# A change to a kernel

A Trainium2 kernel in raw Bass. Each change is traced through the code before it is run; then its result is given, and at the end why.

## The inputs

From the reference program:

~~~python
D_MODEL = 1024
BATCH = 1
SEQ = 1024
DEPTH = 1
PLE_DIM = 256
D_POOL = D_MODEL // 2
POOL_WINDOWS = (2, 4, 8, 16)
N_POOL_GROUPS = len(POOL_WINDOWS)
POOL_GROUP_DIM = D_POOL // N_POOL_GROUPS
SB_HEADS = 8
SB_HEAD_DIM = 64
D_SB = SB_HEADS * SB_HEAD_DIM
Q_BLOCK = 128
D_FF = ((8 * D_MODEL // 3 + 255) // 256) * 256
D_IN = D_POOL + 3 * D_SB + 2 * D_MODEL
RMS_EPS = 1e-6
A_HEADS = 8
A_HEAD_DIM = 64
A_WIDTH = A_HEADS * A_HEAD_DIM
DECAY_LORA = 64
ICLR_LORA = 64
DECAY_SCALE = 0.6065306597
GN_EPS = 64e-5
B_HEADS = 8
QK_NOPE_DIM = 64
QK_ROPE_DIM = 32
V_HEAD_DIM = 64
Q_LORA_RANK = 256
KV_LORA_RANK = 128
B_WIDTH = B_HEADS * V_HEAD_DIM
ROPE_THETA = 10000.0
NORM_EPS = 1e-6
N_BRANCHES = 2
SHIFT_COLS = 3 * A_WIDTH + DECAY_LORA + ICLR_LORA
IN_COLS = SHIFT_COLS + A_WIDTH + Q_LORA_RANK + KV_LORA_RANK + QK_ROPE_DIM + B_WIDTH + N_BRANCHES * D_MODEL
_drawn_inputs = setup_inputs
def setup_inputs(seed=0):
    out = dict(first_inputs(seed))
    for name, value in second_inputs(seed + 1).items():
        if name != "x":
            out[name + "_2"] = value
    return out
def setup_inputs(seed=0):
    import zlib
    import numpy as np
    out = dict(_drawn_inputs(seed))
    spreads = {}
    factors = {'pool_scale': 3.754,
     'norm_ple': 8.0,
     'b_gate_2': 8.0,
     'k_k_2': 48.2,
     'gn_bias_2': 57.728,
     'g_q_2': 8.0,
     'g_kv_2': 7.702,
     'w0_2': 3.371,
     'w_decay_up_2': 6.325,
     'w_iclr_up_2': 2.88,
     'k_a_2': 8.0,
     'gn_gain_2': 8.0}
    for name, (base, spread) in spreads.items():
        noise = np.random.default_rng([zlib.crc32(name.encode()), seed]).standard_normal(out[name].shape)
        drawn = base * np.exp(spread * noise) if base else spread * noise
        out[name] = __import__('jax').numpy.asarray(drawn.astype(out[name].dtype))
    for name, factor in factors.items():
        out[name] = (out[name] * factor).astype(out[name].dtype)
    return out
~~~

## The kernel

This version passes the check below. Parts that the changes do not touch are left out, as marked.

~~~python
from contextlib import ExitStack
import numpy as np
import concourse.bass as bass
from concourse import mybir
F32 = mybir.dt.float32
F32R = mybir.dt.float32r
I32 = mybir.dt.int32
ACT = mybir.ActivationFunctionType
ALU = mybir.AluOpType
AX = mybir.AxisListType
P = 128
D = 1024
S = 1024
# ... lines 14 to 20 stand in the diff
PAIRS = 4
HD = 64
FF = 2816
FF_TILES = FF // P
# ... lines 25 to 28 left out
CH = 64
NC = HALF // CH
LEVELS = 5
ROPE = 32
# ... lines 33 to 46 left out
N_CONST = _at
# ... lines 48 to 55 left out
BLK = {"pool": 0}
TILE = {"pool": 0}
def _stage(name, after, blocks, tiles):
    BLK[name] = BLK[after] + blocks
    TILE[name] = TILE[after] + tiles
# ... lines 61 to 74 left out
    def sem(self, name):
        if name not in self.sems:
            self.sems[name] = self.ctx.enter_context(self.nc.semaphore(name))
        return self.sems[name]
    def at(self, name, offset, shape, dt=F32):
        return self.nc.alloc_sbuf_tensor_at(name, [P, *shape], dt, offset=offset)
def layout(nc, ctx):
    k = Core(nc, ctx)
    kb = 1024
    W = 16512
    K = W + 24 * kb
    H = K + 10 * kb
    X = H + 64 * kb
# ... lines 88 to 92 left out
    k.const = k.at("const", K, [N_CONST])
    k.vec = k.at("vec", V + 12 * kb, [N_VEC])
    k.one = k.at("one", V + 12 * kb + 4 * N_VEC, [1])
    k.h_hi = k.at("h_hi", H, [KT, S], F32R)
    k.h_lo = k.at("h_lo", H + 32 * kb, [KT, S], F32R)
    k.x = k.at("x_res", X, [KT, S])
    k.inv = k.at("inv", V, [S])
# ... lines 100 to 112 left out
    k.u_pad = k.at("u_pad", X, [16 + S])
    k.win = [k.at(f"win{n}", X + (n + 1) * 4160, [16 + S]) for n in range(2)]
    k.pooled = k.at("pooled", X + 3 * 4160, [S])
    k.ya_hi = k.at("ya_hi", C, [4, S], F32R)
    k.ya_lo = k.at("ya_lo", C + 16 * kb, [4, S], F32R)
    k.yb_hi = k.at("yb_hi", C + 32 * kb, [4, S], F32R)
    k.yb_lo = k.at("yb_lo", C + 48 * kb, [4, S], F32R)
# ... lines 120 to 127 stand in the diff
    k.merged = k.at("merged", X, [KT, S])
    k.x_again = k.at("x_again", C, [KT, S])
    k.hid_hi = k.at("hid_hi", C, [SUB, S], F32R)
    k.hid_lo = k.at("hid_lo", C + 32 * kb, [SUB, S], F32R)
# ... lines 132 to 134 left out
    k.cq_hi = k.at("cq_hi", X, [2, S], F32R)
    k.cq_lo = k.at("cq_lo", X + 8 * kb, [2, S], F32R)
# ... lines 137 to 147 left out
    k.mla_vt = k.at("mla_vt", V + 4 * kb, [S])
    k.mla_out = k.at("mla_out", C + 32 * kb, [4, S])
    k.mla_pt = k.at("mla_pt", V + 8 * kb, [2, HALF])
    k.latent = k.at("latent", C + 32 * kb, [3, S])
    k.latent_sq = k.at("latent_sq", C + 44 * kb, [3, S])
    k.latent_std = k.at("latent_std", C + 56 * kb, [2, S])
    k.pos = k.at("pos", V + 4 * kb, [S], I32)
    k.angle = k.at("angle", V + 8 * kb, [S])
    k.turns = k.at("turns", X + 16 * kb, [S])
    k.pe_raw = k.at("pe_raw", X + 20 * kb, [S])
    free = V + 12 * kb + 4 * N_VEC + 32
# ... lines 159 to 164 stand in the diff
    at = X + 3 * 4128
    k.rw_z = k.at("rw_z", at, [S])
    k.rw_sg = k.at("rw_sg", at + 4 * kb, [S])
    k.rw_b = k.at("rw_b", at + 8 * kb, [S])
    k.rw_kk = k.at("rw_kk", at + 12 * kb, [S])
    k.rw_centred = k.at("rw_centred", at + 16 * kb, [HALF])
# ... lines 171 to 182 left out
    at = C + 12 * kb
# ... lines 184 to 192 left out
    k.back = [k.at(f"back{n}", at, [S]) for n, at in enumerate([X + 4 * n * kb for n in (0, 1, 2, 5, 6)] + [C, C + 4 * kb])]
# ... lines 194 to 196 left out
    k.dps = nc.alloc_psum_tensor("dps", [P, 2, S], F32)
    k.aps = nc.alloc_psum_tensor("aps", [P, 4, HALF], F32)
    return k
def const(k, name, lo=0, hi=P):
    a, b = CONST[name]
    return k.const[lo:hi, a:b]
def vec(k, name, n):
    return k.vec[:, bass.ds(n + VEC[name], 1)] if not isinstance(n, int) else k.vec[:, VEC[name] + n:VEC[name] + n + 1]
def one(t, n):
    return t[:, n, :] if isinstance(n, int) else t[:, bass.ds(n, 1), :].rearrange("p a t -> p (a t)")
def dense(k, pe, blk, slot, sub, rhs_hi, rhs_lo, n_k, pair, use, done, rows=P, ready=None,
          first=True, last=True, freed=None):
    pe.wait_ge(k.sem("w_split"), blk + 1)
    if first:
        pe.wait_ge(k.sem(f"pair{pair}_out"), use + 1)
    for t in range(n_k):
        if ready is not None:
            pe.wait_ge(k.sem(ready[0]), ready[1] + t + 1)
        for n, (w, x) in enumerate(((k.w_hi, rhs_hi), (k.w_hi, rhs_lo), (k.w_lo, rhs_hi))):
            for h in range(2):
                mm = k.nc.tensor.matmul(k.dps[0:rows, pair, h * HALF:(h + 1) * HALF], w[:, slot, sub + t, 0:rows],
                                        x(t)[:, h * HALF:(h + 1) * HALF],
                                        start=first and t == 0 and n == 0, stop=last and t == n_k - 1 and n == 2)
        if freed is not None and t < n_k - 1:
            mm.then_inc(k.sem(freed), 1)
    if done is not None:
        mm.then_inc(k.sem(done), 1)
# ... lines 224 to 230 left out
        mm = k.nc.tensor.matmul(k.dps[:, pair, h * HALF:(h + 1) * HALF], w[:, slot, t, :], x[:, t, h * HALF:(h + 1) * HALF],
                                start=n < 2, stop=n >= 6 * KT - 2, skip_group_check=True)
# ... lines 233 to 237 left out
        mm = k.nc.tensor.matmul(k.aps[:, h, :], const(k, "mean"), k.sumsq[:, h * HALF:(h + 1) * HALF],
                                start=True, stop=True)
    mm.then_inc(k.sem("stat_done"), 1)
def fixed_wait(k, act):
    act.wait_ge(k.sem("vec_loaded"), 16)
def gain_of(k, gain, n):
    return k.gain_next[:, n:n + 1] if gain == "next" else vec(k, gain, n)
def split_act(k, act, n, gain=None, src=None):
    src = k.x if src is None else src
    scale = 1.0 if gain is None else gain_of(k, gain, n)
    if not isinstance(n, int):
        fixed_wait(k, act)
    k.nc.scalar.activation(one(k.h_hi, n), one(src, n), ACT.Copy, scale=scale).then_inc(k.sem("h_hi_done"), 1)
def split_dve(k, dve, fill, n, gain=None, src=None):
    src = k.x if src is None else src
    dve.wait_ge(k.sem("h_hi_done"), n + (KT * fill + 1))
    if gain is None:
        ins = k.nc.vector.tensor_tensor(one(k.h_lo, n), one(src, n), one(k.h_hi, n).bitcast(F32), ALU.subtract)
    else:
        ins = k.nc.vector.scalar_tensor_tensor(one(k.h_lo, n), one(src, n), gain_of(k, gain, n),
                                               one(k.h_hi, n).bitcast(F32), ALU.mult, ALU.subtract)
    ins.then_inc(k.sem("h_lo_done"), 1)
def square_wait(k, act, norm, n):
    act.wait_ge(k.sem("sumsq_done"), n + (KT * norm + 1))
def square_act(k, act, norm, n, sq, waited=False):
    if not waited:
        square_wait(k, act, norm, n)
    if not isinstance(n, int) and not waited:
        fixed_wait(k, act)
    k.nc.scalar.activation(sq, one(k.x, n), ACT.Square).then_inc(k.sem("sq_done"), 1)
# ... lines 268 to 272 left out
def sumsq_dve(k, dve, norm, n, sq):
    dve.wait_ge(k.sem("sumsq_done"), n + (KT * norm + 2))
    dve.wait_ge(k.sem("sq_done"), n + (KT * norm + 1))
    k.nc.vector.tensor_tensor(k.sumsq[:, :], k.sumsq[:, :], sq, ALU.add).then_inc(k.sem("sumsq_done"), 1)
# ... lines 277 to 280 left out
def inv_dve(k, dve, norm):
    dve.wait_ge(k.sem("std_done"), norm + 1)
    k.nc.vector.reciprocal(k.inv[:, :], k.std[:, :]).then_inc(k.sem("inv_done"), 1)
    dve.wait_ge(k.sem("inv_done"), norm + 1)
def rows(x):
    return lambda t: x[:, t, :]
def entry_act(k, act, x_t):
    for q in range(4):
        act.dma_start(k.x[:, 2 * q:2 * q + 2, :], x_t[:, 2 * q:2 * q + 2, :]).then_inc(k.sem(f"x_loaded{q}"), 16)
    act.wait_ge(k.sem("vec_loaded"), 16)
    for n in range(KT):
        if n % 2 == 0:
            act.wait_ge(k.sem(f"x_loaded{n // 2}"), 16)
# ... lines 294 to 299 stand in the diff
    for n in range(KT):
        split_dve(k, dve, 0, n, "norm_mix")
        sumsq_dve(k, dve, 0, n, k.sq[n % 2][:, :])
    inv_dve(k, dve, 0)
def pool_pe(k, pe):
    for g in range(POOL_GROUPS):
        dense(k, pe, BLK["pool"] + g, g % 2, 0, rows(k.h_hi), rows(k.h_lo), KT, g % 2, g // 2, "blk_done",
              ready=("h_lo_done", 0) if g == 0 else None)
        if g == 0:
            pe.wait_ge(k.sem("const_loaded"), 16)
            stat(k, pe, 0)
def pool_dve(k, dve):
    v = k.nc.vector
    dve.wait_ge(k.sem("const_loaded"), 16)
    v.memset(k.u_pad[:, 0:16], 0.0).then_inc(k.sem("u_zero"), 1)
    sums = 0
    for g, w in enumerate(WINDOWS):
        dve.wait_ge(k.sem("blk_done"), BLK["pool"] + g + 1)
# ... lines 318 to 320 left out
        v.tensor_tensor(k.u_pad[:, 16:], k.dps[:, g % 2, :], k.inv[:, :], ALU.mult).then_inc(k.sem(f"pair{g % 2}_out"), 1)
        dve.wait_ge(k.sem(f"pair{g % 2}_out"), g // 2 + 2)
        src, reach, step = k.u_pad, 1, 1
        while step < w:
            dst = k.win[0] if src is not k.win[0] else k.win[1]
            v.tensor_tensor(dst[:, reach:], src[:, reach:], src[:, reach - step:16 + S - step],
                            ALU.add).then_inc(k.sem("win_done"), 1)
# ... lines 328 to 334 left out
        v.tensor_tensor(k.pooled[:, 0:16], src[:, 16:32], k.const[:, a:a + 16], ALU.mult).then_inc(k.sem("head_done"), 1)
        v.scalar_tensor_tensor(k.pooled[:, 16:], src[:, 32:], 1.0 / w, k.u_pad[:, 32:], ALU.mult,
                               ALU.subtract).then_inc(k.sem("body_done"), 1)
        dve.wait_ge(k.sem("head_done"), g + 1)
        v.tensor_tensor(k.pooled[:, 0:16], k.pooled[:, 0:16], k.u_pad[:, 16:32], ALU.subtract).then_inc(k.sem("pooled_done"), 1)
        dve.wait_ge(k.sem("pool_hi_done"), g + 1)
        v.tensor_tensor(k.ya_lo[:, g, :], k.pooled[:, :], k.ya_hi[:, g, :].bitcast(F32),
                        ALU.subtract).then_inc(k.sem("pool_lo_done"), 1)
def pool_act(k, act):
    for g in range(POOL_GROUPS):
        act.wait_ge(k.sem("body_done"), g + 1)
        act.wait_ge(k.sem("pooled_done"), g + 1)
# ... lines 347 to 424 stand in the diff
    v.memset(k.sb_q[0][HD:P, :], 0.0)
# ... lines 426 to 496 stand in the diff
        for g in range(2):
            dense(k, pe, blk + g, (j + g) % 2, 0, rows(k.h_hi), rows(k.h_lo), KT, g, use[g], "blk_done")
    def branches(i, j):
        blk, use = i * 6 + (blk0 + 3 * j), [i * 4 + (use0[g] + 2 * j) for g in range(2)]
        dense(k, pe, blk + 2, j, 0, rows(k.ya_hi), rows(k.ya_lo), 4, 0, use[0] + 1, "branch_a_done")
        dense(k, pe, blk + 2, j, 4, rows(k.yb_hi), rows(k.yb_lo), 4, 1, use[1] + 1, "blk_done")
    if ready is None:
# ... lines 504 to 513 left out
def merge_dve(k, dve, blk0, use0):
    v = k.nc.vector
    def gates(i, j):
        blk = i * 6 + (blk0 + 3 * j)
        for g in range(2):
            dve.wait_ge(k.sem("blk_done"), blk + (g + 1))
            v.tensor_tensor(k.tmp[g][:, :], k.dps[:, g, :], k.inv[:, :], ALU.mult).then_inc(k.sem(f"pair{g}_out"), 1)
    def branches(i, j):
        n, blk, use = i * 2 + j, i * 6 + (blk0 + 3 * j), [i * 4 + (use0[g] + 2 * j) for g in range(2)]
        dve.wait_ge(k.sem("branch_a_done"), i * 2 + (j + 1))
        dve.wait_ge(k.sem("gate_done"), i * 4 + (2 * j + 1))
        v.tensor_tensor(one(k.merged, n), k.dps[:, 0, :], k.tmp0[:, :], ALU.mult).then_inc(k.sem("pair0_out"), 1)
        dve.wait_ge(k.sem("blk_done"), blk + 3)
        dve.wait_ge(k.sem("gate_done"), i * 4 + (2 * j + 2))
        v.tensor_tensor(k.tmp1[:, :], k.dps[:, 1, :], k.tmp1[:, :], ALU.mult).then_inc(k.sem("pair1_out"), 1)
        dve.wait_ge(k.sem("pair0_out"), use[0] + 3)
        dve.wait_ge(k.sem("pair1_out"), use[1] + 3)
        v.tensor_tensor(one(k.merged, n), one(k.merged, n), k.tmp1[:, :], ALU.add).then_inc(k.sem("merged_done"), 1)
# ... lines 532 to 543 left out
def merge_act(k, act, use0, bias):
    with act.Fori(0, KT // 2) as i:
        for j in range(2):
            for g in range(2):
                act.wait_ge(k.sem(f"pair{g}_out"), i * 4 + (use0[g] + 2 * j + 2))
                if bias is not None:
                    fixed_wait(k, act)
# ... lines 551 to 553 left out
    act.wait_ge(k.sem("blk_done"), blk_end)
# ... lines 555 to 570 left out
def out_dve(k, dve):
# ... lines 572 to 574 left out
    def add(i, j):
        n = i * 2 + j
        dve.wait_ge(k.sem("blk_done"), i * 2 + (BLK["out"] + j + 1))
# ... lines 578 to 592 left out
    act.wait_ge(k.sem("blk_done"), BLK["out"])
# ... lines 594 to 604 left out
    act.wait_ge(k.sem("blk_done"), BLK["ffn"])
    act.wait_ge(k.sem("pair1_out"), KT // 2 + TILE["out"] // 2 + 1)
# ... lines 607 to 609 left out
def ffn_places():
    before, blk, tile = 0, BLK["ffn"], TILE["ffn"]
    for c, n in enumerate(FF_CHUNKS):
        yield c, n, before, blk, tile, blk + 2 * n, tile + 2 * n
        before, blk, tile = before + n, blk + 2 * n + KT, tile + 2 * n + KT
def ffn_pe(k, pe):
    for c, n_f, before, blk, tile, blk_d, tile_d in ffn_places():
        def gate(i, ready=None):
            dense(k, pe, i * 2 + blk, 0, 0, rows(k.h_hi), rows(k.h_lo), KT, 0, i + tile // 2, "blk_done", ready=ready)
        def up(i):
            dense(k, pe, i * 2 + (blk + 1), 1, 0, rows(k.h_hi), rows(k.h_lo), KT, 1, i + tile // 2, "blk_done")
# ... lines 621 to 629 left out
                dense(k, pe, i * 2 + (blk_d + j), j, 0, rows(k.hid_hi), rows(k.hid_lo), n_f, j, i + tile_d // 2, "blk_done",
                      ready=("hid_lo_done", before) if j == 0 else None)
def ffn_dve(k, dve):
    v = k.nc.vector
    for c, n_f, before, blk, tile, blk_d, tile_d in ffn_places():
        with dve.Fori(0, n_f) as i:
            dve.wait_ge(k.sem("blk_done"), i * 2 + (blk + 1))
            v.tensor_tensor(k.tmp0[:, :], k.dps[:, 0, :], k.inv[:, :], ALU.mult).then_inc(k.sem("pair0_out"), 1)
            dve.wait_ge(k.sem("blk_done"), i * 2 + (blk + 2))
            v.tensor_tensor(k.tmp1[:, :], k.dps[:, 1, :], k.inv[:, :], ALU.mult).then_inc(k.sem("pair1_out"), 1)
            dve.wait_ge(k.sem("silu_done"), i + (before + 1))
            dve.wait_ge(k.sem("pair1_out"), i + (tile // 2 + 2))
# ... lines 642 to 651 left out
                dve.wait_ge(k.sem("blk_done"), i * 2 + (blk_d + j + 1))
# ... lines 653 to 658 left out
    for c, n_f, before, blk, tile, blk_d, tile_d in ffn_places():
        with act.Fori(0, n_f) as i:
            act.wait_ge(k.sem("pair0_out"), i + (tile // 2 + 2))
# ... lines 662 to 675 left out
    b, use = BLK["ple"], TILE["ple"] // 2
# ... lines 677 to 688 left out
    b, use = BLK["ple"], TILE["ple"] // 2
# ... lines 690 to 698 left out
        dve.wait_ge(k.sem("blk_done"), b + GATE_AT[n] + 1)
        v.tensor_tensor(k.tmp[n % 2][:, :], k.dps[:, 0, :], k.inv[:, :], ALU.mult).then_inc(k.sem("pair0_out"), 1)
        dve.wait_ge(k.sem("ple_gate_done"), n + 1)
        dve.wait_ge(k.sem("pair1_out"), use + n + 2)
# ... lines 703 to 720 left out
    b, use = BLK["ple"], TILE["ple"] // 2
    act.wait_ge(k.sem("blk_done"), b)
# ... lines 723 to 731 left out
            act.wait_ge(k.sem("blk_done"), b + PROJ_AT[n // 4] + 1)
        if n >= 4:
            act.wait_ge(k.sem("ple_x_done"), n - 3)
        a.activation(k.p_proj[:, n % 4, :], k.dps[:, 1, :], ACT.Copy).then_inc(k.sem("pair1_out"), 1)
    def sigmoid(n):
        act.wait_ge(k.sem("pair0_out"), use + n + 2)
# ... lines 738 to 759 left out
    act.wait_ge(k.sem("blk_done"), BLK["mla"])
# ... lines 761 to 771 left out
        mm = k.nc.tensor.matmul(k.aps[:, 2 + h, :], const(k, "mean"), k.sumsq[:, h * HALF:(h + 1) * HALF], start=True, stop=True)
# ... lines 773 to 781 left out
def latent_pe(k, pe):
    b = BLK["mla"]
    mul = k.nc.tensor.matmul
# ... lines 785 to 792 left out
        mm = mul(k.aps[:, 2 + h, :], const(k, "mean"), k.latent_sq[:, 2, h * HALF:(h + 1) * HALF], start=True, stop=True)
# ... lines 794 to 796 left out
        mm = mul(k.aps[:, h, :], const(k, "rope_sum", HD, P), k.pe_raw[HD:P, h * HALF:(h + 1) * HALF], start=True, stop=True)
# ... lines 798 to 806 left out
def latent_dve(k, dve):
    v = k.nc.vector
    r = CONST["rope"][0]
    col = lambda n: k.const[:, r + n:r + n + 1]
# ... lines 811 to 826 left out
    dve.wait_ge(k.sem("blk_done"), BLK["mla"] + 1)
    v.tensor_tensor(k.pe_raw[HD:P, :], k.dps[HD:P, 0, :], k.inv[HD:P, :], ALU.mult).then_inc(k.sem("pair0_out"), 1)
    angle(3, 8)
    def take(n, pair, use):
        dve.wait_ge(k.sem("blk_done"), BLK["mla"] + n + 2)
        v.tensor_tensor(k.latent[:, (n + 2) % 3, :], k.dps[:, pair, :], k.inv[:, :], ALU.mult).then_inc(k.sem(f"pair{pair}_out"), 1)
    def low(n, out, gain, at):
        dve.wait_ge(k.sem("latent_hi_done"), n)
        hi, lo = (k.ckv_hi, k.ckv_lo) if gain == "g_kv" else (k.cq_hi, k.cq_lo)
# ... lines 836 to 841 left out
    dve.wait_ge(k.sem("pair0_out"), LATENT_USE + 2)
# ... lines 843 to 855 left out
def latent_act(k, act, std_t):
# ... lines 857 to 860 left out
    def latent(n, pair, use, hi, gain, at):
        act.wait_ge(k.sem(f"pair{pair}_out"), use + 2)
        a.activation(k.latent_sq[:, n, :], k.latent[:, n, :], ACT.Square).then_inc(k.sem("latent_sq_done"), 1)
        a.activation(hi[:, at, :], k.latent[:, n, :], ACT.Copy, scale=vec(k, gain, at)).then_inc(k.sem("latent_hi_done"), 1)
    def root(n, bank, width):
        act.wait_ge(k.sem("latent_stat_done"), n + 1)
        a.activation(k.latent_std[:, n, :], k.aps[:, bank:bank + 2, :].rearrange("p a b -> p (a b)"), ACT.Sqrt, bias=EPS,
                     scale=D / width).then_inc(k.sem("latent_std_done"), 1)
# ... lines 869 to 872 left out
    a.activation(k.mla_k[HD:P, :], k.aps[HD:P, 0:2, :].rearrange("p a b -> p (a b)"), ACT.Copy).then_inc(k.sem("pe_key_done"), 1)
# ... lines 874 to 878 left out
GROUPS = [(b, g, min(4, b + 1 - g)) for b in range(KT) for g in range(0, b + 1, 4)]
# ... lines 880 to 892 left out
def mla_gate_dve(k, dve, i):
    dve.wait_ge(k.sem("blk_done"), mla_block(i))
    k.nc.vector.tensor_tensor(one(k.mla_gate, i), k.dps[:, 0, :], k.inv[:, :], ALU.mult).then_inc(k.sem("pair0_out"), 1)
# ... lines 896 to 901 left out
def mla_pair_pe(k, pe, i, end):
    mul, ident = k.nc.tensor.matmul, const(k, "ident")
    for h in range(2):
        def scores(b):
            n = i * 16 + (8 * h + b + 1)
            r = b % 2
            if b >= 2:
                pe.wait_ge(k.sem("mla_exp_done"), n - 2)
            for lo in range(0, (b + 1) * P, HALF):
                hi = min(lo + HALF, (b + 1) * P)
# ... lines 912 to 918 stand in the diff
            c = i * 2 * N_GROUPS + (N_GROUPS * h + g)
            pe.wait_ge(k.sem("mla_exp_done"), i * 16 + (8 * h + b + 1))
            if g:
                pe.wait_ge(k.sem("mla_pt_done"), c)
            for t in range(n):
                mm = k.nc.tensor.transpose(k.dps[:, 1, t * P:(t + 1) * P], k.mla_p[:, b % 2, (first + t) * P:(first + t + 1) * P], ident)
            mm.then_inc(k.sem("mla_t_done"), 1)
        def values(g):
            b, first, n = GROUPS[g]
            pe.wait_ge(k.sem("mla_pt_done"), i * 2 * N_GROUPS + (N_GROUPS * h + g + 1))
            for t in range(n):
                mm = mul(k.dps[:, 1, HALF + b * HD:HALF + (b + 1) * HD], k.mla_pt[:, g % 2, t * P:(t + 1) * P],
                         k.mla_v[:, h, first + t, :], start=g == 0 and t == 0, stop=first + t == b, skip_group_check=True)
            mm.then_inc(k.sem("mla_pv_done"), 1)
        def ahead(step):
            if h == 0:
                step(k, pe, i, 1)
# ... lines 936 to 947 stand in the diff
        pe.wait_ge(k.sem("mla_v_done"), i * 2 + (h + 1))
        if h:
            pe.wait_ge(k.sem("mla_o_done"), i * 2 + 1)
        g = 0
        for s in range(2, KT + 2):
            if s < KT:
                scores(s)
# ... lines 955 to 968 left out
        mm = k.nc.tensor.transpose(k.aps[:, 2 + b // 4, b % 4 * P:(b % 4 + 1) * P], k.mla_o[:, b, :], ident)
# ... lines 970 to 977 left out
def mla_proj_dve(k, dve, i, h):
    v = k.nc.vector
    use = mla_use(i, h)
    dve.wait_ge(k.sem("mla_proj_done"), i * 3 + (2 * h + 1))
    v.tensor_tensor(k.mla_q[:, :], k.dps[:, 0, :], k.inv_q[:, :], ALU.mult).then_inc(k.sem("pair0_out"), 1)
    dve.wait_ge(k.sem("pair0_out"), use + 2)
    v.tensor_tensor(k.mla_q[HD:P, :], k.mla_q[HD:P, :], k.trig[HD:P, :], ALU.mult).then_inc(k.sem("mla_q_done"), 1)
    if h:
        dve.wait_ge(k.sem("blk_done"), mla_block(i) + 1)
# ... lines 987 to 989 left out
    v.tensor_tensor(k.mla_vt[HD:P, :], k.dps[HD:P, 0, :], k.inv_kv[HD:P, :], ALU.mult).then_inc(k.sem("pair0_out"), 1)
def mla_pair_dve(k, dve, i, end):
    v = k.nc.vector
    for h in range(2):
        for b in range(KT):
# ... lines 995 to 997 left out
            v.tensor_reduce(k.mla_max[:, r, 0:1], k.aps[:, 2 * r:2 * r + 2, :].rearrange("p a b -> p (a b)")[:, 0:(b + 1) * P],
                            AX.X, ALU.max).then_inc(k.sem("mla_max_done"), 1)
# ... lines 1000 to 1021 left out
            act.wait_ge(k.sem("mla_vtr_done"), i * 2 + (h + 1))
# ... lines 1023 to 1040 left out
                act.wait_ge(k.sem("pair0_out"), i * MLA_USES + (MLA_USE0 + 2))
# ... lines 1042 to 1045 left out
        self.sem, self.names = sem, names
# ... lines 1047 to 1060 left out
RW_USES = 5
# ... lines 1062 to 1074 left out
    def at(self, steps, name):
        n = len(steps.names)
        return self.i * (2 * n) + (self.g * n + steps.names.index(name) + 1)
# ... lines 1078 to 1085 left out
HEADS = tuple(slice(h * HD, (h + 1) * HD) for h in range(2))
# ... lines 1087 to 1089 left out
    for head in HEADS:
        mm = k.nc.tensor.matmul(out[head], lhs[head], rhs[head], start=start, stop=stop, skip_group_check=True)
    return mm
def rw_pe(k, pe):
    mul = k.nc.tensor.matmul
# ... lines 1095 to 1097 left out
    for n, use in enumerate((RW_USE0 + 1, RW_USE1)):
# ... lines 1099 to 1106 left out
def rw_pair_pe(k, pe, i, before):
    mul = k.nc.tensor.matmul
    blk, use0, use1 = rw_block(i), i * RW_USES + (RW_USE0 + 1), i * RW_USES + RW_USE1
    pe.wait_ge(k.sem("rw_up_loaded"), i * 16 + 16)
    for n, (use, done) in enumerate(((use0, "rw_w_done"), (use1, "rw_a_done"))):
# ... lines 1112 to 1118 left out
        mm = mul(k.aps[:, h, :], const(k, "headsum"), k.rw_e[:, h * HALF:(h + 1) * HALF], start=True, stop=True)
# ... lines 1120 to 1122 left out
    first, last = Half(k, i, 0), Half(k, i, 1)
# ... lines 1124 to 1127 left out
def rw_half_pe(k, pe, u, before, tiles):
# ... lines 1129 to 1132 left out
    def fill(n):
        nonlocal filled
        for at in range(filled, min(filled + n, 6 * KT * len(tiles))):
            lo = at % (6 * KT)
            dense_part(k, pe, *tiles[at // (6 * KT)], "blk_done", lo, lo + 1)
        filled = min(filled + n, 6 * KT * len(tiles))
    def free(name):
# ... lines 1140 to 1144 left out
    def turned(name, lhs):
        ident = const(k, "pair_ident")
# ... lines 1147 to 1175 left out
        mm = both(k, bank(k, "v_tm")[:, c * CH:(c + 1) * CH], k.rw_v[:, t], const(k, "pair_ident"))
# ... lines 1177 to 1213 left out
        at = slice(c % 2 * HD, (c % 2 + 1) * HD)
# ... lines 1215 to 1228 left out
        mm = both(k, k.aps[:, 3, t], m["u"][:, c, :], m["arbt"][:, c, :], start=False)
# ... lines 1230 to 1242 left out
    dve.wait_ge(k.sem("blk_done"), BLK["rwkv"] + 2)
    v.tensor_tensor(k.rw_r, k.dps[:, 0, :], k.inv[:, :], ALU.mult).then_inc(k.sem("pair0_out"), 1)
    dve.wait_ge(k.sem("pair0_out"), RW_USE0 + 2)
# ... lines 1246 to 1261 left out
def rw_pair_dve(k, dve, i, before):
    v = k.nc.vector
    blk, use = rw_block(i), (i * RW_USES + (RW_USE0 + 1), i * RW_USES + RW_USE1)
    def take(n, seq, pair, nth):
        dve.wait_ge(k.sem("blk_done"), blk + (n + 1))
        v.tensor_tensor(seq, k.dps[:, pair, :], k.inv[:, :], ALU.mult).then_inc(k.sem(f"pair{pair}_out"), 1)
        dve.wait_ge(k.sem(f"pair{pair}_out"), use[pair] + (nth + 2))
# ... lines 1269 to 1277 left out
    dve.wait_ge(k.sem("pair0_out"), use[0] + 3)
# ... lines 1279 to 1297 left out
    first, last = Half(k, i, 0), Half(k, i, 1)
# ... lines 1299 to 1308 left out
def rw_ahead_dve(k, dve, u, steps):
# ... lines 1310 to 1314 left out
    mul = lambda name, x, y: v.tensor_tensor(out[name], x, y, ALU.mult)
    for n in steps:
        name = AHEAD.names[n]
        if name == "rp":
            u.wait(dve, EXPS, "p")
            ins = mul("rp", k.rw_r[:, ts], p[:, :])
        elif name == "kkp":
            u.wait(dve, EXPS, "pp")
            ins = mul("kkp", k.rw_kk[:, ts], pp[:, :])
# ... lines 1324 to 1437 left out
def rw_pair_act(k, act, i, before, w_up, branches, gates):
# ... lines 1439 to 1456 left out
    first, last = Half(k, i, 0), Half(k, i, 1)
# ... lines 1458 to 1485 left out
def rw_half_act(k, act, u, before, after, branches, gates):
# ... lines 1487 to 1489 left out
    def copy(name):
        u.wait(act, PRODUCTS, name)
        a.activation(flat(m[name]), bank(k, name), ACT.Copy).then_inc(k.sem("rw_copy"), 1)
# ... lines 1493 to 1522 left out
def rw_result_act(k, act, u, step):
    a = k.nc.scalar
    done = k.sem("rw_y_copy")
# ... lines 1526 to 1538 left out
def back_tile(k, n):
    hi, lo = (k.yb2_hi, k.yb2_lo) if n < PAIRS else (k.ya2_hi, k.ya2_lo)
# ... lines 1541 to 1555 left out
def back_pool(k, pool):
    for n in range(BACK):
        hi, lo = back_tile(k, n)
# ... lines 1559 to 1578 left out
def merge2_dve(k, dve):
    v = k.nc.vector
    def scale(n, g):
# ... lines 1582 to 1785 left out
def stream(i):
    blocks = []
    def put(*parts):
        b, at = np.zeros((P, SUB, P), np.float32), 0
        for a in parts:
            b[:, at:at + a.shape[1], :a.shape[2]] = a
            at += a.shape[1]
        blocks.append(b)
    col = lambda w, n: tiles(w)[:, :, n * P:(n + 1) * P]
    w_in = i["w_in"][0]
    q0, k0, v0, a0, b0 = 4, 8, 12, 16, 24
# ... lines 1797 to 1806 stand in the diff
        put(col(i["w_branch_a"][0], n), col(i["w_branch_b"][0], n))
    for n in range(KT):
        put(col(i["w_out"][0], n))
    f = 0
    for n_f in FF_CHUNKS:
        for t in range(f, f + n_f):
            put(col(i["w_ffn_gate"][0], t))
            put(col(i["w_ffn_up"][0], t))
# ... lines 1815 to 1821 left out
    w_in = i["w_in_2"]
# ... lines 1823 to 1827 left out
    turned = np.r_[half:ROPE, 0:half]
# ... lines 1829 to 1851 left out
    def put(name, a):
        a = a.reshape(-1, P).T
        v[:, VEC[name]:VEC[name] + a.shape[1]] = a
# ... lines 1855 to 1879 left out
~~~

## The check

Each version is built for the chip and then run in the instruction-level simulator with its race detector on. The run must end, and the outputs must be finite and agree with the reference within bounds. A version can fail by a data race, a semaphore race, a deadlock, NaN or inf, wrong values, a read of memory that it has not written, or a refusal by the build. The simulator fills memory that was never written with NaN and refuses most reads of bytes that still belong to an earlier tile.

## Change 1, to the kernel above

~~~diff
--- before.py
+++ after.py
@@ -14,7 +14,7 @@
 HALF = 512
 KT = D // P
 SUB = 8
-NEG = -1.0e30
+NEG = -2.0 ** 100
 EPS = 1e-6
 POOL_GROUPS = 4
 WINDOWS = (2, 4, 8, 16)
@@ -120,8 +120,8 @@
     k.sb_q = [k.at(f"sb_q{h}", X + 4 * h * kb, [S]) for h in range(2)]
     k.sb_k = k.at("sb_k", X + 8 * kb, [S])
     k.sb_v = k.at("sb_v", X + 12 * kb, [KT, P])
-    k.sb_a = k.at("sb_a", X + 16 * kb, [2, S])
-    k.sb_f = k.at("sb_f", X + 24 * kb, [2, S])
+    k.sb_a = k.at("sb_a", X + 16 * kb, [2 * S])
+    k.sb_f = k.at("sb_f", X + 24 * kb, [2 * S])
     k.sb_vt = k.at("sb_vt", V + 4 * kb, [S])
     k.sb_o = k.at("sb_o", V + 4 * kb, [KT, P])
     k.sb_at = k.at("sb_at", V + 8 * kb, [2, HALF])
@@ -159,6 +159,9 @@
     k.mla_max = k.at("mla_max", free, [2, 2])
     k.gain_next = k.at("gain_next", free + 192, [KT])
     k.mla_sum = k.at("mla_sum", free + 32, [2, 2, KT])
+    k.ident_r = k.at("ident_r", free + 192, [P], F32R)
+    k.sb_mask_r = k.at("sb_mask_r", free + 192 + 512, [P], F32R)
+    k.mla_mask_r = k.at("mla_mask_r", K + 4 * N_CONST + 32 + 512, [P], F32R)
     k.zero = k.at("zero", free + 160, [1])
     k.rw_pad = [k.at(f"rw_{name}", X + 4128 * n, [S + 1]) for n, name in enumerate("rkv")]
     k.rw_r, k.rw_k, k.rw_v = (t[:, 1:S + 1] for t in k.rw_pad)
@@ -294,6 +297,9 @@
         split_act(k, act, n, "norm_mix")
         square_act(k, act, 0, n, k.sq[n % 2][:, :])
     inv_act(k, act, 0)
+    act.wait_ge(k.sem("const_loaded"), 16)
+    for out, name in ((k.ident_r, "ident"), (k.sb_mask_r, "sb_mask"), (k.mla_mask_r, "mla_mask")):
+        k.nc.scalar.activation(out[:, :], const(k, name), ACT.Copy).then_inc(k.sem("masks_done"), 1)
 def entry_dve(k, dve):
     dve.wait_ge(k.sem("vec_loaded"), 16)
     sumsq_begin(k, dve, 0)
@@ -347,78 +353,109 @@
         k.nc.scalar.activation(k.ya_hi[:, g, :], k.pooled[:, :], ACT.Copy).then_inc(k.sem("pool_hi_done"), 1)
 UNITS = [(0, b) for b in range(KT)] + [(1, b) for b in range(KT - 1, -1, -1)]
 N_UNITS = len(UNITS)
+SMALL = HALF // P
+HALVES = [(0,), (1,), (2,), (3,), (0, 1), (2, 3), (0, 1), (2, 3)]
+HALVES += [(0, 1), (2, 3), (0, 1), (2, 3), (0,), (1,), (2,), (3,)]
+PREV = [max((v for v in range(u) if set(HALVES[v]) & set(HALVES[u])), default=None) for u in range(N_UNITS)]
 TURNS = [(u, first, min(4, b + 1 - first)) for u, (h, b) in enumerate(UNITS) for first in range(0, b + 1, 4)]
 N_TURNS = len(TURNS)
 UNIT_END = [max(g for g, t in enumerate(TURNS) if t[0] == u) for u in range(N_UNITS)]
 HEAD_END = [max(g for g, t in enumerate(TURNS) if UNITS[t[0]][0] == h) for h in range(2)]
+def turned_after(s):
+    upto = lambda s: s - (3 if s < N_UNITS and UNITS[s][1] < SMALL else 2) if s >= 0 else -1
+    done = max([upto(r) for r in range(s)], default=-1)
+    return range(max(done, -1) + 1, upto(s) + 1)
+def sb_part(t, u):
+    return t[:, HALVES[u][0] * HALF:HALVES[u][0] * HALF + (UNITS[u][1] + 1) * P]
 def unit_turns(u):
     return [g for g, t in enumerate(TURNS) if t[0] == u]
 def sb_z(k, u):
-    return k.aps[:, 2 * (u % 2):2 * (u % 2) + 2, :].rearrange("p a b -> p (a b)")
+    return sb_part(k.aps[:, :, :].rearrange("p a b -> p (a b)"), u)
 def sb_turned(k, g):
     return k.dps[:, 1 - g % 2, 0:HALF]
 def sb_sums(k, h):
     return k.dps[:, 1 - h, HALF:]
 def sb_pe(k, pe):
+    pe.wait_ge(k.sem("sb_pad_done"), 1)
+    pe.wait_ge(k.sem("masks_done"), 3)
+    sb_pair_pe(k, pe, 0, None)
+    with pe.Fori(1, PAIRS) as i:
+        sb_pair_pe(k, pe, i, i - 1)
+    sb_result_pe(k, pe, PAIRS - 1)
+def sb_result_pe(k, pe, i):
+    pe.wait_ge(k.sem("sb_o_done"), i * 2 + 2)
+    for b in range(KT):
+        mm = k.nc.tensor.transpose(k.aps[:, b // 4, b % 4 * P:(b % 4 + 1) * P], k.sb_o[:, b, :], const(k, "ident"))
+    mm.then_inc(k.sem("sb_ot_done"), 1)
+def sb_pair_pe(k, pe, i, before):
     mul, ident = k.nc.tensor.matmul, const(k, "ident")
-    pe.wait_ge(k.sem("sb_pad_done"), 1)
-    with pe.Fori(0, PAIRS) as i:
-        blk, use = i * 4 + BLK["sb"], i * 2 + TILE["sb"] // 2
-        dense(k, pe, blk, 0, 0, rows(k.h_hi), rows(k.h_lo), KT, 0, use, "blk_done")
-        dense(k, pe, blk + 1, 1, 0, rows(k.h_hi), rows(k.h_lo), KT, 1, use, "blk_done")
-        dense(k, pe, blk + 2, 0, 0, rows(k.h_hi), rows(k.h_lo), KT, 0, use + 1, "blk_done")
-        def scores(u):
-            h, b = UNITS[u]
-            if u >= 2:
-                pe.wait_ge(k.sem("sb_beta_done"), i * N_UNITS + (u - 1))
-            for lo in range(0, (b + 1) * P, HALF):
-                hi = min(lo + HALF, (b + 1) * P)
-                mm = mul(sb_z(k, u)[:, lo:hi], k.sb_q[h][:, b * P:(b + 1) * P], k.sb_k[:, lo:hi],
-                         start=True, stop=False, skip_group_check=True)
-            mm = mul(sb_z(k, u)[:, b * P:(b + 1) * P], ident, const(k, "sb_mask"), start=False, stop=True, skip_group_check=True)
-            mm.then_inc(k.sem("sb_z_done"), 1)
-        def turn(g):
-            u, first, n = TURNS[g]
-            pe.wait_ge(k.sem("sb_a_done"), i * N_UNITS + (u + 1))
-            if g >= 2:
-                pe.wait_ge(k.sem("sb_at_done"), i * N_TURNS + (g - 1))
-            for t in range(n):
-                mm = k.nc.tensor.transpose(sb_turned(k, g)[:, t * P:(t + 1) * P], k.sb_a[:, u % 2, (first + t) * P:(first + t + 1) * P], ident)
-            mm.then_inc(k.sem("sb_t_done"), 1)
-        def values(g):
-            u, first, n = TURNS[g]
-            h, b = UNITS[u]
-            pe.wait_ge(k.sem("sb_at_done"), i * N_TURNS + (g + 1))
-            for t in range(n):
-                mm = mul(sb_sums(k, h)[:, b * HD:(b + 1) * HD], k.sb_at[:, g % 2, t * P:(t + 1) * P],
-                         k.sb_v[:, first + t, h * HD:(h + 1) * HD], start=g in (0, HEAD_END[0] + 1) and t == 0,
-                         stop=first + t == b, skip_group_check=True)
-            mm.then_inc(k.sem("sb_pv_done"), 1)
+    blk, use = i * 4 + BLK["sb"], i * 2 + TILE["sb"] // 2
+    branch = (lambda t: one(k.ya_hi, i), lambda t: one(k.ya_lo, i), 1)
+    part = (rows(k.h_hi), rows(k.h_lo), KT)
+    def turn_values():
         pe.wait_ge(k.sem("pair0_out"), use + 2)
-        pe.wait_ge(k.sem("pair1_out"), use + 2)
-        pe.wait_ge(k.sem("sb_y_done"), i + 1)
-        scores(0)
-        pe.wait_ge(k.sem("pair0_out"), use + 3)
         for b in range(KT):
             mm = k.nc.tensor.transpose(k.aps[:, 2 + b // 4, (b % 4) * P:(b % 4 + 1) * P], k.sb_vt[:, b * P:(b + 1) * P], ident)
         mm.then_inc(k.sem("sb_vtr_done"), 1)
-        pe.wait_ge(k.sem("sb_v_done"), i + 1)
-        scores(1)
-        for s in range(2, N_UNITS + 2):
-            if s < N_UNITS:
-                scores(s)
-            for g in unit_turns(s - 2):
+    if before is None:
+        dense(k, pe, blk, 0, 0, *part, 0, use, "blk_done")
+        dense(k, pe, blk + 1, 1, 0, *part, 1, use, "blk_done")
+        turn_values()
+        dense(k, pe, blk + 2, 0, 0, *part, 0, use + 1, "blk_done")
+        pe.wait_ge(k.sem("pool_lo_done"), POOL_GROUPS)
+        dense(k, pe, blk + 3, 1, 0, *branch, 1, use + 1, "blk_done")
+    else:
+        dense(k, pe, blk, 0, 0, *branch, 1, use, "blk_done")
+        sb_result_pe(k, pe, before)
+        dense(k, pe, blk + 1, 1, 0, *part, 0, use, "blk_done")
+        dense(k, pe, blk + 2, 0, 0, *part, 1, use + 1, "blk_done")
+        turn_values()
+        dense(k, pe, blk + 3, 1, 0, *part, 0, use + 1, "blk_done")
+    def scores(u):
+        h, b = UNITS[u]
+        if PREV[u] is not None:
+            pe.wait_ge(k.sem("sb_beta_done"), i * N_UNITS + (PREV[u] + 1))
+        if u in (2, 3):
+            pe.wait_ge(k.sem("sb_v_done"), i + 1)
+        if b >= SMALL and UNITS[u - 1][1] < SMALL:
+            pe.wait_ge(k.sem("pair0_out"), use + 3)
+        for lo in range(0, (b + 1) * P, HALF):
+            hi = min(lo + HALF, (b + 1) * P)
+            mm = mul(sb_z(k, u)[:, lo:hi], k.sb_q[h][:, b * P:(b + 1) * P], k.sb_k[:, lo:hi],
+                     start=True, stop=False, skip_group_check=True)
+        mm = mul(sb_z(k, u)[:, b * P:(b + 1) * P], k.ident_r[:, :], k.sb_mask_r[:, :], start=False, stop=True, skip_group_check=True)
+        mm.then_inc(k.sem("sb_z_done"), 1)
+    def turn(g):
+        u, first, n = TURNS[g]
+        pe.wait_ge(k.sem("sb_a_done"), i * N_UNITS + (u + 1))
+        if g >= 2:
+            pe.wait_ge(k.sem("sb_at_done"), i * N_TURNS + (g - 1))
+        for t in range(n):
+            mm = k.nc.tensor.transpose(sb_turned(k, g)[:, t * P:(t + 1) * P], sb_part(k.sb_a, u)[:, (first + t) * P:(first + t + 1) * P], ident)
+        mm.then_inc(k.sem("sb_t_done"), 1)
+    def values(g):
+        u, first, n = TURNS[g]
+        h, b = UNITS[u]
+        pe.wait_ge(k.sem("sb_at_done"), i * N_TURNS + (g + 1))
+        for t in range(n):
+            mm = mul(sb_sums(k, h)[:, b * HD:(b + 1) * HD], k.sb_at[:, g % 2, t * P:(t + 1) * P],
+                     k.sb_v[:, first + t, h * HD:(h + 1) * HD], start=g in (0, HEAD_END[0] + 1) and t == 0,
+                     stop=first + t == b, skip_group_check=True)
+        mm.then_inc(k.sem("sb_pv_done"), 1)
+    pe.wait_ge(k.sem("sb_k_done"), i + 1)
+    pe.wait_ge(k.sem("sb_y_done"), i + 1)
+    for s in range(N_UNITS + 2):
+        if s < N_UNITS:
+            scores(s)
+        if s == SMALL - 1:
+            pe.wait_ge(k.sem("pair0_out"), use + 3)
+            pe.wait_ge(k.sem("pair1_out"), use + 3)
+        for u in turned_after(s):
+            for g in unit_turns(u):
                 turn(g)
                 if g:
                     values(g - 1)
-        values(N_TURNS - 1)
-        pe.wait_ge(k.sem("pool_lo_done"), POOL_GROUPS)
-        pe.wait_ge(k.sem("sb_o_done"), i * 2 + 1)
-        dense(k, pe, blk + 3, 1, 0, lambda t: one(k.ya_hi, i), lambda t: one(k.ya_lo, i), 1, 1, use + 1, "blk_done")
-        pe.wait_ge(k.sem("sb_o_done"), i * 2 + 2)
-        for b in range(KT):
-            mm = k.nc.tensor.transpose(k.aps[:, b // 4, b % 4 * P:(b % 4 + 1) * P], k.sb_o[:, b, :], ident)
-        mm.then_inc(k.sem("sb_ot_done"), 1)
+    values(N_TURNS - 1)
 def sb_dve(k, dve):
     v = k.nc.vector
     v.memset(k.zero[:, :], 0.0)
@@ -426,71 +463,101 @@
     v.memset(k.sb_q[1][0:HD, :], 0.0).then_inc(k.sem("sb_pad_done"), 1)
     dve.wait_ge(k.sem("sb_pad_done"), 1)
     dve.sem_inc(k.sem("sb_y_done"), 1)
-    with dve.Fori(0, PAIRS) as i:
-        blk, use = i * 4 + BLK["sb"], i * 2 + TILE["sb"] // 2
-        dve.wait_ge(k.sem("blk_done"), blk + 1)
-        for h, head in enumerate(HEADS):
-            ins = v.scalar_tensor_tensor(k.sb_q[h][head, :], k.dps[head, 0, :], HD ** -0.5, k.inv[head, :], ALU.mult, ALU.mult)
-        ins.then_inc(k.sem("pair0_out"), 1)
-        dve.wait_ge(k.sem("blk_done"), blk + 2)
-        v.tensor_tensor(k.sb_k[:, :], k.dps[:, 1, :], k.inv[:, :], ALU.mult).then_inc(k.sem("pair1_out"), 1)
-        dve.wait_ge(k.sem("blk_done"), blk + 3)
-        v.tensor_tensor(k.sb_vt[:, :], k.dps[:, 0, :], k.inv[:, :], ALU.mult).then_inc(k.sem("pair0_out"), 1)
-        for u in range(N_UNITS):
-            w = (UNITS[u][1] + 1) * P
-            fail, a = k.sb_f[:, u % 2, :], k.sb_a[:, u % 2, :]
-            n = i * N_UNITS + (u + 1)
-            back = fail[:, 0:w][:, ::-1]
-            dve.wait_ge(k.sem("sb_f_done"), n)
-            v.tensor_tensor_scan(back, back, k.zero[:, 0:1].to_broadcast([P, w]), 1.0, ALU.mult, ALU.add).then_inc(k.sem("sb_scan_done"), 1)
-            dve.wait_ge(k.sem("sb_scan_done"), n)
-            dve.wait_ge(k.sem("sb_beta_done"), n)
-            v.tensor_tensor(a[:, 0:w - 1], a[:, 0:w - 1], fail[:, 1:w], ALU.mult).then_inc(k.sem("sb_a_done"), 1)
+    sb_pair_dve(k, dve, 0, None)
+    with dve.Fori(1, PAIRS) as i:
+        sb_pair_dve(k, dve, i, i - 1)
+    sb_result_dve(k, dve, PAIRS - 1)
+def sb_result_dve(k, dve, i):
+    dve.wait_ge(k.sem("sb_yb_hi_done"), i + 1)
+    k.nc.vector.tensor_tensor(one(k.yb_lo, i), k.aps[:, 0:2, :].rearrange("p a b -> p (a b)"), one(k.yb_hi, i).bitcast(F32),
+                              ALU.subtract).then_inc(k.sem("sb_y_done"), 1)
+def sb_pair_dve(k, dve, i, before):
+    v = k.nc.vector
+    blk = i * 4 + BLK["sb"]
+    n_v, n_q, n_k = (1, 2, 3) if before is None else (2, 3, 4)
+    def branch():
         dve.wait_ge(k.sem("sb_ya_hi_done"), i + 1)
         v.scalar_tensor_tensor(one(k.ya_lo, i), k.dps[:, 1, :], vec(k, "pool_scale", i), one(k.ya_hi, i).bitcast(F32),
                                ALU.mult, ALU.subtract).then_inc(k.sem("pair1_out"), 1)
-        dve.wait_ge(k.sem("sb_yb_hi_done"), i + 1)
-        v.tensor_tensor(one(k.yb_lo, i), k.aps[:, 0:2, :].rearrange("p a b -> p (a b)"), one(k.yb_hi, i).bitcast(F32),
-                        ALU.subtract).then_inc(k.sem("sb_y_done"), 1)
+    if before is not None:
+        branch()
+        sb_result_dve(k, dve, before)
+    dve.wait_ge(k.sem("blk_done"), blk + n_v)
+    v.tensor_tensor(k.sb_vt[:, :], k.dps[:, 0, :], k.inv[:, :], ALU.mult).then_inc(k.sem("pair0_out"), 1)
+    dve.wait_ge(k.sem("blk_done"), blk + n_q)
+    for h, head in enumerate(HEADS):
+        ins = v.scalar_tensor_tensor(k.sb_q[h][head, :], k.dps[head, 1, :], HD ** -0.5, k.inv[head, :], ALU.mult, ALU.mult)
+    ins.then_inc(k.sem("pair1_out"), 1)
+    dve.wait_ge(k.sem("blk_done"), blk + n_k)
+    for t, done in ((slice(0, HALF), "sb_k_done"), (slice(HALF, S), "pair0_out")):
+        v.tensor_tensor(k.sb_k[:, t], k.dps[:, 0, t], k.inv[:, t], ALU.mult).then_inc(k.sem(done), 1)
+    if before is None:
+        branch()
+    for u in range(N_UNITS):
+        fail, a, w = sb_part(k.sb_f, u), sb_part(k.sb_a, u), (UNITS[u][1] + 1) * P
+        n = i * N_UNITS + (u + 1)
+        back = fail[:, ::-1]
+        dve.wait_ge(k.sem("sb_f_done"), n)
+        v.tensor_tensor_scan(back, back, k.zero[:, 0:1].to_broadcast([P, w]), 1.0, ALU.mult, ALU.add).then_inc(k.sem("sb_scan_done"), 1)
+        dve.wait_ge(k.sem("sb_scan_done"), n)
+        dve.wait_ge(k.sem("sb_beta_done"), n)
+        v.tensor_tensor(a[:, 0:w - 1], a[:, 0:w - 1], fail[:, 1:w], ALU.mult).then_inc(k.sem("sb_a_done"), 1)
 def sb_act(k, act):
+    sb_pair_act(k, act, 0, None)
+    with act.Fori(1, PAIRS) as i:
+        sb_pair_act(k, act, i, i - 1)
+    sb_result_act(k, act, PAIRS - 1)
+def sb_result_act(k, act, i):
+    act.wait_ge(k.sem("sb_ot_done"), i + 1)
+    fixed_wait(k, act)
+    k.nc.scalar.activation(one(k.yb_hi, i), k.aps[:, 0:2, :].rearrange("p a b -> p (a b)"), ACT.Copy).then_inc(k.sem("sb_yb_hi_done"), 1)
+def sb_pair_act(k, act, i, before):
     a = k.nc.scalar
-    def copy(i, g):
+    def copy(g):
         u, first, n = TURNS[g]
         act.wait_ge(k.sem("sb_t_done"), i * N_TURNS + (g + 1))
         if g >= 2:
             act.wait_ge(k.sem("sb_pv_done"), i * N_TURNS + (g - 1))
         a.activation(k.sb_at[:, g % 2, 0:n * P], sb_turned(k, g)[:, 0:n * P], ACT.Copy).then_inc(k.sem("sb_at_done"), 1)
-    def take(i, h):
+    def take(h):
         act.wait_ge(k.sem("sb_pv_done"), i * N_TURNS + (HEAD_END[h] + 1))
         a.activation(k.sb_o[:, :, h * HD:(h + 1) * HD], sb_sums(k, h).rearrange("p (a b) -> p a b", a=KT), ACT.Copy).then_inc(k.sem("sb_o_done"), 1)
-    with act.Fori(0, PAIRS) as i:
-        act.wait_ge(k.sem("sb_vtr_done"), i + 1)
-        for s in range(N_UNITS + 2):
-            if s < N_UNITS:
-                z, w = sb_z(k, s), (UNITS[s][1] + 1) * P
-                act.wait_ge(k.sem("sb_z_done"), i * N_UNITS + (s + 1))
-                if s >= 2:
-                    act.wait_ge(k.sem("sb_a_done"), i * N_UNITS + (s - 1))
-                a.activation(k.sb_f[:, s % 2, 0:w], z[:, 0:w], ACT.Sigmoid, scale=-1.0).then_inc(k.sem("sb_f_done"), 1)
-            if s == 0:
-                a.activation(k.sb_v[:, :, :].rearrange("p a b -> p (a b)"), k.aps[:, 2:4, :].rearrange("p a b -> p (a b)"),
-                             ACT.Copy).then_inc(k.sem("sb_v_done"), 1)
-            if s >= 2:
-                for g in unit_turns(s - 2):
-                    copy(i, g)
-            if s < N_UNITS:
-                if s >= 2:
-                    act.wait_ge(k.sem("sb_t_done"), i * N_TURNS + (UNIT_END[s - 2] + 1))
-                a.activation(k.sb_a[:, s % 2, 0:w], z[:, 0:w], ACT.Sigmoid).then_inc(k.sem("sb_beta_done"), 1)
-            if s == KT + 3:
-                take(i, 0)
-        take(i, 1)
-        act.wait_ge(k.sem("blk_done"), i * 4 + (BLK["sb"] + 4))
+    def branch(n):
+        act.wait_ge(k.sem("blk_done"), i * 4 + (BLK["sb"] + n))
         fixed_wait(k, act)
         a.activation(one(k.ya_hi, i), k.dps[:, 1, :], ACT.Copy, scale=vec(k, "pool_scale", i)).then_inc(k.sem("sb_ya_hi_done"), 1)
-        act.wait_ge(k.sem("sb_ot_done"), i + 1)
-        fixed_wait(k, act)
-        a.activation(one(k.yb_hi, i), k.aps[:, 0:2, :].rearrange("p a b -> p (a b)"), ACT.Copy).then_inc(k.sem("sb_yb_hi_done"), 1)
+    if before is not None:
+        branch(1)
+        sb_result_act(k, act, before)
+    act.wait_ge(k.sem("sb_vtr_done"), i + 1)
+    a.activation(k.sb_v[:, :, :].rearrange("p a b -> p (a b)"), k.aps[:, 2:4, :].rearrange("p a b -> p (a b)"),
+                 ACT.Copy).then_inc(k.sem("sb_v_done"), 1)
+    if before is None:
+        branch(4)
+    def beta(u):
+        if PREV[u] is not None:
+            act.wait_ge(k.sem("sb_t_done"), i * N_TURNS + (UNIT_END[PREV[u]] + 1))
+        a.activation(sb_part(k.sb_a, u), sb_z(k, u), ACT.Sigmoid).then_inc(k.sem("sb_beta_done"), 1)
+    betas = turned = 0
+    for s in range(N_UNITS + 2):
+        if s < N_UNITS:
+            act.wait_ge(k.sem("sb_z_done"), i * N_UNITS + (s + 1))
+            if PREV[s] is not None:
+                act.wait_ge(k.sem("sb_a_done"), i * N_UNITS + (PREV[s] + 1))
+            a.activation(sb_part(k.sb_f, s), sb_z(k, s), ACT.Sigmoid, scale=-1.0).then_inc(k.sem("sb_f_done"), 1)
+            if s == betas and (PREV[s] is None or PREV[s] < turned):
+                beta(s)
+                betas += 1
+        for u in turned_after(s):
+            for g in unit_turns(u):
+                copy(g)
+            turned = u + 1
+        while betas <= min(s, N_UNITS - 1) and (PREV[betas] is None or PREV[betas] < turned):
+            beta(betas)
+            betas += 1
+        if s == KT + 3:
+            take(0)
+    take(1)
 def merge_pe(k, pe, blk0, use0, ready=None):
     def gates(i, j):
         blk, use = i * 6 + (blk0 + 3 * j), [i * 4 + (use0[g] + 2 * j) for g in range(2)]
@@ -912,7 +979,7 @@
                 mm = mul(k.aps[:, 2 * r + lo // HALF, 0:hi - lo], k.mla_q[:, b * P:(b + 1) * P], k.mla_k[:, lo:hi],
                          start=True, stop=False, skip_group_check=True)
             at = b * P % HALF
-            mm = mul(k.aps[:, 2 * r + b * P // HALF, at:at + P], ident, const(k, "mla_mask"), start=False, stop=True, skip_group_check=True)
+            mm = mul(k.aps[:, 2 * r + b * P // HALF, at:at + P], k.ident_r[:, :], k.mla_mask_r[:, :], start=False, stop=True, skip_group_check=True)
             mm.then_inc(k.sem("mla_s_done"), 1)
         def turn(g):
             b, first, n = GROUPS[g]
@@ -936,12 +1003,11 @@
             elif not end:
                 step(k, pe, i + 1, 0)
         pe.wait_ge(k.sem("pair0_out"), mla_use(i, h) + 3)
-        for b in range(KT):
-            mm = mul(k.dps[:, 1, b * HD:(b + 1) * HD], k.mla_vt[HD:P, b * P:(b + 1) * P], const(k, "ident", HD, P)[:, HD:P],
-                     start=True, stop=True)
-        mm.then_inc(k.sem("mla_vtr_done"), 1)
         pe.wait_ge(k.sem("mla_q_done"), i * 2 + (h + 1))
         scores(0)
+        for b in range(KT):
+            mm = k.nc.tensor.transpose(k.dps[:, 1, b * HD:(b + 1) * HD], k.mla_vt[HD:P, b * P:(b + 1) * P], const(k, "ident", HD, P)[:, HD:P])
+        mm.then_inc(k.sem("mla_vtr_done"), 1)
         if h == 0:
             pe.wait_ge(k.sem("mla_out_done"), i + 1)
         scores(1)
@@ -1797,10 +1863,10 @@
     for g in range(POOL_GROUPS):
         put(col(w_in, g))
     for g in range(PAIRS):
-        put(col(w_in, q0 + g))
-        put(col(w_in, k0 + g))
-        put(col(w_in, v0 + g))
-        put(i["w_pool"][0, g][:, None, :])
+        projections = [col(w_in, at + g) for at in (v0, q0, k0)]
+        branch = i["w_pool"][0, g][:, None, :]
+        for part in (*projections, branch) if g == 0 else (branch, *projections):
+            put(part)
     for n in range(KT):
         put(col(w_in, a0 + n))
         put(col(w_in, b0 + n))
~~~

### Trace

1. Hunks in order.
 - `NEG` becomes -2^100.
 - `sb_a` and `sb_f` become flat `[2 * S]`.
 - New F32R tiles: `ident_r` (`free + 192`), `sb_mask_r` (`free + 704`), `mla_mask_r` (past `const`).
 - `entry_act` fills them and increments `masks_done` three times.
 - The stick-breaking stage gets per-unit halves (`HALVES`, `PREV`, `turned_after`). Pair 0 is peeled and the previous pair's result is moved into the next pair.
 - MLA scores use the F32R mask. The value matmuls become transposes placed after `scores(0)`.
 - The weight stream order changes.

2. Weight order. For g = 0 the stream gives v, q, k, branch, and PE takes `blk` to `blk + 3` as v, q, k, branch. For g > 0 it gives branch, v, q, k, and PE does the same. Slots alternate 0,1,0,1. DVE uses `n_v, n_q, n_k` = 1,2,3 or 2,3,4. ACT uses `branch(4)` or `branch(1)`. These agree.

3. Pair counts. Each pair index adds two to `pair0_out` (`sb_vt`, second half of `sb_k`) and two to `pair1_out` (q, branch). With i = 0, q reaches use+2 and the branch use+3. With i = 1 the branch comes first and q second, and q's dense waits use+2. Every count is reached by an instruction ahead of its waiter.

4. Units. b runs 0..7 then 7..0. `PREV` is None four times, then 1,3,4,5,6,7,8,9,10,10,11,11. `turned_after` is empty for s = 0..2, then {0}, {1,2}, {3}, {4}, up to {9} at s = 11, empty at 12, then {10}, {11}, {12}, {13,14}, {15}. All 16 units appear once.

5. Does ACT deadlock against PE?
 - s = 0..3: betas 0..3 go at once.
 - s = 4: beta 4 has `PREV` 1, and `turned` is 1, so it comes after the copies of units 1 and 2.
 - s = 5: `scores(5)` wants beta count 4, already present.
 - s = 12: beta 12 is deferred, and `scores(13)` wants count 11, present.
 - s = 13: the copy of unit 10 releases betas 12 and 13.
 - s = 14: `scores(14)` wants 12, and f14 wants `sb_a_done` 12, which needs beta 11, done at s = 11.
 - s = 15: beta 15 goes at once.
 - `take(0)` at s = 11 needs the last values of unit 7, issued with unit 8's first turn at s = 10.
 No cycle appears.

6. PSUM reuse. The old `sb_o_done` i*2+1 wait is gone, and for i > 0 the branch dense overwrites pair 1, whose second bank held head 0's sums. Is `take(0)` finished? `values(N_TURNS - 1)` waits for the last `sb_at_done`. That copy is behind `take(0)` on ACT, whose queue the Trainium skill gives as strict FIFO. Pair 0 holds head 1's sums and is touched only after `sb_result_pe` waits `sb_o_done` i*2+2.

7. The `aps` banks. `turn_values` writes banks 2 and 3 after the same wait, so betas 14 and 15 have read them. `scores(0)` and `scores(1)` wait `sb_y_done` i+1, covering the result's read of banks 0 and 1. Units 2 and 3 wait `sb_v_done`.

8. SBUF aliases. `sb_vt` and `sb_o` share V+4 KiB. DVE writes the next `sb_vt` only after `sb_result_dve`, behind `sb_yb_hi_done`, behind `sb_ot_done`. ACT writes `sb_o` after `sb_vtr_done`. `sb_k`'s first half alone serves b < 4, signalled by `sb_k_done`; unit 4 waits `pair0_out` use+3. q precedes k on DVE.

9. MLA value turn. A [64,128] input with a [64,64] identity on partitions 64..127 gives [128,64], the same result. `scores(0)` uses `aps`, the transposes use `dps` pair 1, and `mla_q_done` does not depend on `mla_vtr_done` in the printed DVE code. This closes.

10. Mask numbers. -2^100 is a power of two, so an F32R copy should not round it, and identity times mask gives it or 0. PE waits `masks_done` 3 before first use.

11. Are the new tiles' bytes free until their last read? From `free`: `mla_max` takes 16 bytes; `mla_sum` 128 from 32, to 160; `zero` 4 at 160. Then `k.gain_next = k.at("gain_next", free + 192, [KT])` covers 192..224, and `k.ident_r = k.at("ident_r", free + 192, [P], F32R)` covers 192..704. Bytes 192..224 belong to both: columns 0..7 of `ident_r` are the eight gains.

12. Is `gain_next` live? `gain_of` returns it for gain "next", and `split_act` and `split_dve` scale by it. The entry norm uses "norm_mix", so "next" serves a later norm. Its write and the calls using it are in lines left out. `ident_r` is written once at entry and read from the first pair through every MLA `scores`. No printed line refills it.

13. What follows either way? If the gains land after entry and before MLA, columns 0..7 of the stationary operand are gains. Output row m < 8 then receives the sum over p of gain[p, m] · mask[p, n] instead of mask[m, n]. For a causal mask, row m gets a huge term in columns 1..m that should stay open. Rows 1..7 of each diagonal block lose legitimate keys, with finite softmax results. If the gains were written before the entry copy, the later norm would scale by identity entries, also finite and wrong. If the gains' write is unordered with ACT's write or PE's reads, it would instead be a data race; the gains' write is not printed.

14. `mla_mask_r` sits at K + 4·`N_CONST` + 544. `N_CONST` and its neighbours are left out, so no sum is formed.

15. Weighing. The reordered pipeline closes throughout. The shared 32 bytes of `gain_next` and `ident_r` are certain from the layout, and both names have users. A gain write ordered by the stage sequence is the likelier reading, which spoils the MLA diagonal mask with finite values; a race on that write is second. The forecast is wrong values.

Verdict before the run: it gives wrong values (chance of passing: 12 in 100).

### Result

The version read memory that it had not written, or went out of bounds.

~~~text
RuntimeError: Attempt to read data for sbuf tensor ident_r_122 (id: 79) accessed memory that's potentially conflicting with
  - gain_next_120 (line 80, 
~~~

## Trying a fix

Step 11 found this: bytes 192 to 224 past `free`. The message gives `ident_r_122` id 79 as the tile read, and `gain_next_120` line 80; it is cut there. Moving `zero` to `free + 16` opens 160 to 192 for `gain_next`, without growing the area.

~~~diff
--- before.py
+++ after.py
@@ -158,10 +158,10 @@
     free = V + 12 * kb + 4 * N_VEC + 32
     k.mla_max = k.at("mla_max", free, [2, 2])
-    k.gain_next = k.at("gain_next", free + 192, [KT])
+    k.gain_next = k.at("gain_next", free + 160, [KT])
     k.mla_sum = k.at("mla_sum", free + 32, [2, 2, KT])
     k.ident_r = k.at("ident_r", free + 192, [P], F32R)
     k.sb_mask_r = k.at("sb_mask_r", free + 192 + 512, [P], F32R)
     k.mla_mask_r = k.at("mla_mask_r", K + 4 * N_CONST + 32 + 512, [P], F32R)
-    k.zero = k.at("zero", free + 160, [1])
+    k.zero = k.at("zero", free + 16, [1])
     k.rw_pad = [k.at(f"rw_{name}", X + 4128 * n, [S + 1]) for n, name in enumerate("rkv")]
     k.rw_r, k.rw_k, k.rw_v = (t[:, 1:S + 1] for t in k.rw_pad)
~~~

The bytes past `free` become `mla_max` 0 to 16, `zero` 16 to 20, `mla_sum` 32 to 160, `gain_next` 160 to 192, `ident_r` 192 to 704 and `sb_mask_r` 704 to 1216: disjoint, with the same end. The new start of `zero` is a multiple of 4 but perhaps not of 32. A left-out tile over `mla_mask_r`, or a fault later in the run, remains the main risk. Passing is likelier than not. Chance of passing: 77 in 100.

The patched version was refused by the build.

~~~text
AssertionError: SBUF tensor zero_125 offset=227952 not aligned to 32
  line 1943, in kernel: program(nc, ctx, t, len(arrays["w_stream"]), out)
  line 1760, in program: k = layout(nc, ctx)
  line 165, in layout: k.zero = k.at("zero", free + 16, [1])
  line 80, in at: return self.nc.alloc_sbuf_tensor_at(name, [P, *shape], dt, offset=offset)
~~~

### A second try, on top of the first

The run shows that the first patch fell short. Its placement of `zero` was illegal, and the shared bytes were not yet put to the test. The message, from `layout` line 165 through `at` line 80, gives `zero_125` offset 227952 as not aligned to 32. That offset is `free + 16`, so `free` is 227936, or 7123 times 32, and 16 past it cannot pass. `zero` has to return to `free + 160`. The aligned gap from there then has no 32 bytes for `gain_next`, since 160 to 192 holds `zero`. `ident_r` and `sb_mask_r` fill 192 to 1216. The next aligned start, `free + 1216`, is 229152, and 32 bytes end at 229184. The Trainium skill's SBUF page gives 224 KiB per partition, 229376 bytes, so the tile fits there; a left-out tile in those bytes is unlikely.

~~~diff
--- before.py
+++ after.py
@@ -158,10 +158,10 @@
     free = V + 12 * kb + 4 * N_VEC + 32
     k.mla_max = k.at("mla_max", free, [2, 2])
-    k.gain_next = k.at("gain_next", free + 160, [KT])
+    k.gain_next = k.at("gain_next", free + 192 + 1024, [KT])
     k.mla_sum = k.at("mla_sum", free + 32, [2, 2, KT])
     k.ident_r = k.at("ident_r", free + 192, [P], F32R)
     k.sb_mask_r = k.at("sb_mask_r", free + 192 + 512, [P], F32R)
     k.mla_mask_r = k.at("mla_mask_r", K + 4 * N_CONST + 32 + 512, [P], F32R)
-    k.zero = k.at("zero", free + 16, [1])
+    k.zero = k.at("zero", free + 160, [1])
     k.rw_pad = [k.at(f"rw_{name}", X + 4128 * n, [S + 1]) for n, name in enumerate("rkv")]
     k.rw_r, k.rw_k, k.rw_v = (t[:, 1:S + 1] for t in k.rw_pad)
~~~

All starts past `free` are now multiples of 32, and `gain_next` at 1216 to 1248 lies beyond `sb_mask_r`, apart from `ident_r`. The end, 229184, leaves 192 bytes of the partition. The risks are a left-out tile in the newly used 32 bytes, one under `mla_mask_r`, whose neighbours are not printed, or a later fault that the first one hid. The traced pipeline closes, so passing is likely. Chance of passing: 82 in 100.

The patched version passed the check.

The run confirms that separate, 32-aligned bytes for `gain_next` and `ident_r` satisfy the check; the patched version was not run on a chip. The patch cures the fault and gives up only 32 further bytes of the partition, with no order added and no part of the change undone. Moving `ident_r` and `sb_mask_r` up by 32 bytes would reach the same end. The first try's "without growing the area" held, but its `free + 16` broke the build's alignment rule. The second try's "`zero` has to return to `free + 160`" was too strict: `zero` needed only a free start that is a multiple of 32, and `free + 1216` would have been one, with `gain_next` at `free + 160`. That left-out tiles spare the new bytes was a guess, which the passing run supports.

## Why change 1 failed

The rule comes from the stated check: most reads of bytes that still belong to another tile are refused. The reads at stake are the mask matmuls in `scores`, `k.ident_r[:, :], k.sb_mask_r[:, :]` and its MLA twin; which one tripped is not printed. Since `ident_r` is written only at entry, likely the gains were written after that and before the refused read. Before the change no printed tile shared the bytes of `gain_next`, and the mask matmuls took `ident` from `const`.

A chip would likely be harmed too, though not run: the code gives both tensors one address, so a later write of `gain_next` destroys columns 0 to 7 of `ident_r`, and a later write of `ident_r` destroys all of `gain_next`. A read of the overwritten tensor after that gives wrong mask rows or wrong gains.

The first patch showed a second rule: the build refuses an SBUF tensor placed through this kernel's `at` whose offset is not a multiple of 32.

The trace in hindsight. Steps 11 and 12 found the cause: "Bytes 192..224 belong to both" and "No printed line refills it." The error is in steps 13 and 15, which carried the overlap on to finite wrong values. They assumed that the simulator would let a matmul read `ident_r` columns last written under the name `gain_next`. The refusal comes before any output can be compared, so a refused read ranks above wrong values.

Step 14 formed no sum for `mla_mask_r`; the patched version keeps that tile where the change put it and passes.

The trace named no separate second fault; its race was another consequence of the same overlap, which the patched version does not have.

To carry over. When a change places a new tile at a hand-written offset, compare its byte range with every tile that can lie there, whichever base the other offset is written from. If two live tiles overlap, forecast the refused read ahead of wrong values, because this simulator stops at most such reads. When moving a tile to mend it, keep its offset a multiple of 32.
